# A change to a kernel

A Trainium2 kernel in Tile for eight cores. Each change is traced through the code before it is run; then its result is given, and at the end why.

## The inputs

From the reference program:

~~~python
D_MODEL = 1024
BATCH = 1
SEQ = 256
DEPTH = 1
D_MIX = D_MODEL
ATTN_WIDTH = D_MIX // 2
CONV_WIDTH = D_MIX - ATTN_WIDTH
N_HEADS = 8
HEAD_DIM = ATTN_WIDTH // N_HEADS
CONV_KERNEL = 31
MOBA_BLOCK = 256
MOBA_TOPK = 3
Q_CHUNK = 64
ROPE_THETA = 10000.0
D_FF = -(-8 * D_MODEL // (3 * 256)) * 256
EPS = 1e-6
D_IN = 3 * ATTN_WIDTH + 2 * CONV_WIDTH
kernel_name = "hymba_conformer_moba_swiglu"
_drawn_inputs = setup_float32
def setup_float32(seed: int = 0) -> dict:
    key = jax.random.key(0)
    ks = jax.random.split(key, 16)
    f32 = jnp.float32
    L = DEPTH
    def nrm(k, shape, scale):
        return jax.random.normal(k, shape, f32) * scale
    return {
        "x": jax.random.normal(ks[0], (BATCH, SEQ, D_MODEL), f32),
        "norm1_g": 1.0 + nrm(ks[1], (L, D_MODEL), 0.02),
        "w_in": nrm(ks[2], (L, D_MODEL, D_IN), D_MODEL ** -0.5),
        "glu_b": nrm(ks[3], (L, 2 * CONV_WIDTH), 0.02),
        "q_norm_g": 1.0 + nrm(ks[4], (L, HEAD_DIM), 0.02),
        "k_norm_g": 1.0 + nrm(ks[5], (L, HEAD_DIM), 0.02),
        "dw_w": nrm(ks[6], (L, CONV_KERNEL, CONV_WIDTH), CONV_KERNEL ** -0.5),
        "dw_b": nrm(ks[7], (L, CONV_WIDTH), 0.02),
        "conv_ln_g": 1.0 + nrm(ks[8], (L, CONV_WIDTH), 0.02),
        "conv_ln_b": nrm(ks[9], (L, CONV_WIDTH), 0.02),
        "w_out": nrm(ks[10], (L, D_MIX, D_MODEL), D_MIX ** -0.5),
        "norm2_g": 1.0 + nrm(ks[11], (L, D_MODEL), 0.02),
        "w_gate": nrm(ks[12], (L, D_MODEL, D_FF), D_MODEL ** -0.5),
        "w_up": nrm(ks[13], (L, D_MODEL, D_FF), D_MODEL ** -0.5),
        "w_down": nrm(ks[14], (L, D_FF, D_MODEL), D_FF ** -0.5),
    }
def setup_float32(seed=0):
    import zlib
    import numpy as np
    out = dict(_drawn_inputs(seed))
    spreads = {}
    factors = {'norm1_g': 4.977,
     'glu_b': 6.43,
     'q_norm_g': 8.0,
     'k_norm_g': 8.0,
     'dw_b': 9.299,
     'conv_ln_g': 19.186,
     'conv_ln_b': 19.161,
     'norm2_g': 4.096}
    for name, (base, spread) in spreads.items():
        noise = np.random.default_rng([zlib.crc32(name.encode()), seed]).standard_normal(out[name].shape)
        drawn = base * np.exp(spread * noise) if base else spread * noise
        out[name] = __import__('jax').numpy.asarray(drawn.astype(out[name].dtype))
    for name, factor in factors.items():
        out[name] = (out[name] * factor).astype(out[name].dtype)
    return out
def setup_inputs():
    return {k: jnp.asarray(v).astype(jnp.bfloat16) for k, v in setup_float32(0).items()}
~~~

## The kernel

This version passes the check below.

~~~python
import numpy as np
from concourse import mybir
import concourse.bass as bass
F32 = mybir.dt.float32
BF = mybir.dt.bfloat16
ALU = mybir.AluOpType
ACTF = mybir.ActivationFunctionType
AX = mybir.AxisListType
G = [list(range(8))]
ALLAX = ("core_a", "core_b", "hbm")
def input_shard_spec():
    return {
        "w_out": (None, None, ALLAX),
        "w_gate": (None, None, ALLAX),
        "w_up": (None, None, ALLAX),
        "w_down": (None, None, ALLAX),
        "dw_w": (None, None, ALLAX),
        "dw_b": (None, ALLAX),
        "conv_ln_g": (None, ALLAX),
        "conv_ln_b": (None, ALLAX),
        "norm2_g": (None, ALLAX),
    }
def _consts():
    pos = np.arange(256, dtype=np.float32)
    inv = (10000.0 ** (-np.arange(0, 64, 2, dtype=np.float32) / 64)).astype(np.float32)
    ang = pos[:, None] * inv[None, :]
    cos, sin = np.cos(ang), np.sin(ang)
    tab = np.stack([cos, -sin, sin], 1).reshape(2, 128, 3, 32).transpose(1, 0, 2, 3)
    return tab.reshape(128, 192)
def kernel(tc, ins, outs):
    nc = tc.nc
    cs_d = nc.inline_tensor(_consts(), name="c_cs")
    x = ins["x"][0]
    out = outs[0][0]
    w_in = ins["w_in"][0]
    sync = mybir.DependencyInfo(mybir.DependencyClass.Sync, mybir.DependencyReason.DATA)
    def after(later, earlier):
        tc.add_manual_dep(later.ins, earlier.ins.name, sync, reason="load placement")
    with tc.sbuf_pool(name="sb", bufs=1) as sb, tc.psum_pool(name="ps", bufs=1) as ps, \
            nc.allow_non_contiguous_dma(reason="column slices"):
        T = lambda shape, dt, name: sb.tile(shape, dt, name=name)
        def P(shape, dt, name, tag):
            return ps.tile(shape, dt, name=name, tag=tag, bufs=4 if tag == "mm" else 2)
        stg = T([128, 8, 4], F32, "stg")
        SP = ((0, 64), (64, 64), (128, 128))
        mix = [T([128, 8, n], BF, f"mix{q}") for q, (_, n) in enumerate(SP)]
        h2 = [T([128, 8, 128], BF, f"h2_{t}") for t in range(2)]
        s2g = [T([128, 8, 1], F32, f"s2g{t}") for t in range(2)]
        ag = [[T([128, w, 128], BF, f"ag{t}{f}") for f, w in enumerate((8, 8, 6))] for t in range(2)]
        y = [T([128, 8, 128], BF, f"y{t}") for t in range(2)]
        shared = [stg] + s2g + mix + h2 + ag[0] + ag[1] + y
        xh = [T([128, 2, 512], BF, f"xh{c}") for c in range(2)]
        g1n = T([8, 128], BF, "g1n")
        win = [T([128, 8, 64], BF, f"win{b}") for b in range(5)]
        cs = T([128, 192], F32, "cs")
        gqk = T([128, 2, 64], BF, "gqk")
        dwn = T([31, 64], BF, "dwn")
        glun = T([2, 64], BF, "glun")
        dwbn = T([1, 64], BF, "dwbn")
        lnn = T([2, 64], BF, "lnn")
        g2n = T([1, 128], BF, "g2n")
        x_own = T([128, 2, 128], BF, "x_own")
        wout = T([128, 8, 128], BF, "wout")
        wg = T([128, 8, 352], BF, "wg")
        wu = T([128, 8, 352], BF, "wu")
        wd = T([128, 22, 128], BF, "wd")
        xr = x.rearrange("(t p) f -> p t f", p=128)
        wv = w_in.rearrange("(k p) (b f) -> p k b f", p=128, f=512)
        with tc.manual_schedule(), \
                tc.collective(replica_groups=G, shared_outs=[t[:] for t in shared], sems=15) as cc:
            sem_st, *sem_q, sem_y0, sem_y1 = cc.sems
            sem_m, sem_h, sem_s, sem_f = sem_q[0:3], sem_q[3:6], sem_q[6:8], sem_q[8:12]
            def loads(items):
                done, todo, group = {}, [], []
                for k, (eng, tile, o, i) in enumerate(items):
                    if not isinstance(eng, tuple):
                        if group:
                            done[(s, 16 * len(group))] = group
                        s, group = tc.alloc_semaphore(f"ld_{tile.name}"), []
                    group.append(tile[:])
                    todo.append((eng[0] if isinstance(eng, tuple) else eng, o, i, s))
                done[(s, 16 * len(group))] = group
                with tc.tile_critical(done=done):
                    for eng, o, i, s in todo:
                        eng.dma_start(out=o, in_=i).then_inc(s, 16)
            def gather(dst, src, sem, pattern="R p f -> S p R f", **sizes):
                inc = cc.remote_dma_broadcast_einops(dst, src, remote_sem=sem, repeat=pattern, strict_dest=False,
                                                      sizes=sizes or None)
                cc.wait_inc(sem, inc, acquire=[dst])
            dum = T([128, 512], BF, "dum")
            nc.vector.memset(dum[:], 0.0)
            junk = T([1, 4], F32, "junk")
            nc.scalar.preload_act_table(ACTF.Exp)
            nc.scalar.dma_start(out=g1n[:], in_=ins["norm1_g"][0].rearrange("(k f) -> k f", f=128))
            for c in range(2):
                nc.sync.dma_start(out=xh[c][:], in_=xr[:, :, c * 512:(c + 1) * 512])
            nc.sync.dma_start(out=dwn[:], in_=ins["dw_w"][0])
            apid = nc.scalar.partition_id()
            for b in (4, 3):
                nc.scalar.dma_start(out=win[b][:], in_=wv[:, :, b, bass.ds(apid * 64, 64)])
            spid = nc.sync.partition_id()
            glu2 = ins["glu_b"][0].rearrange("(u f) -> u f", u=2)[:, bass.ds(spid * 64, 64)]
            wl = [(nc.sync, win[b], win[b][:], wv[:, :, b, bass.ds(spid * 64, 64)]) for b in range(3)]
            nc.sync.dma_start(out=glun[:], in_=glu2)
            nc.sync.dma_start(out=win[0][:], in_=wv[:, :, 0, bass.ds(spid * 64, 64)])
            loads(wl[1:2] + [((nc.sync,), dwbn, dwbn[:], ins["dw_b"][:, :])] + wl[2:3])
            nc.sync.dma_start(out=g2n[:], in_=ins["norm2_g"][:, :])
            for i, n in enumerate(("conv_ln_g", "conv_ln_b")):
                nc.sync.dma_start(out=lnn[i:i + 1, :], in_=ins[n][:, :])
            onesf = T([128, 128], F32, "ones")
            nc.gpsimd.memset(onesf[:], 1.0)
            ident = T([128, 128], BF, "ident")
            nc.gpsimd.affine_select(out=ident[:], in_=onesf[:], pattern=[[-1, 128]], compare_op=ALU.is_equal,
                                    fill=0.0, base=0, channel_multiplier=1)
            nc.gpsimd.dma_start(out=cs[:], in_=cs_d[:, :])
            for i, n in enumerate(("q_norm_g", "k_norm_g")):
                nc.gpsimd.dma_start(out=gqk[:, i, :], in_=ins[n][0].partition_broadcast(128))
            mask = T([128, 256], BF, "mask")
            nc.vector.memset(mask[:], 0.0)
            nc.gpsimd.affine_select(out=mask[:, 128:256], in_=mask[:, 0:128], pattern=[[-1, 128]],
                                    compare_op=ALU.is_ge, fill=-1e30, base=0, channel_multiplier=1)
            hsh = T([128, 288], BF, "hsh")
            nc.vector.memset(hsh[:, 0:30], 0.0)
            nc.vector.memset(hsh[:, 285:288], 0.0)
            mhalf = T([128, 4], F32, "mhalf")
            nc.vector.memset(mhalf[:], -0.5)
            onecb = T([128, 1], BF, "onecb")
            nc.vector.memset(onecb[:], 1.0)
            onesr = T([1, 128], BF, "onesr")
            nc.vector.memset(onesr[:], 1.0)
            identf = T([128, 128], F32, "identf")
            nc.vector.tensor_copy(identf[:], ident[:])
            ident2 = T([128, 64], BF, "ident2")
            for h in range(2):
                hs = slice(64 * h, 64 * h + 64)
                nc.vector.tensor_copy(ident2[hs, :], ident[hs, hs])
            part512 = T([128, 64], F32, "part512")
            nc.vector.memset(part512[:], 1.0 / 512)
            eps8 = T([128, 8], F32, "eps8")
            nc.vector.memset(eps8[:], 1e-6 / 8)
            warm = [0]
            def dummies(n, wp=None, tag="sm"):
                if wp is None:
                    warm[0] += 1
                    wp = P([128, 512], F32, f"warm{warm[0]}", tag)[:]
                for _ in range(n):
                    nc.tensor.matmul(wp, lhsT=dum[:, 0:128], rhs=dum[:], start=True, stop=True)
            nc.sync.dma_start(out=x_own[:], in_=xr[:, :, bass.ds(spid * 128, 128)])
            wov = ins["w_out"][0].rearrange("(s r p) f -> s p r f", s=2, p=64)
            for s in range(2):
                nc.sync.dma_start(out=wout[64 * s:64 * s + 64], in_=wov[s])
            wgv = ins["w_gate"][0].rearrange("(k p) f -> p k f", p=128)
            wuv = ins["w_up"][0].rearrange("(k p) f -> p k f", p=128)
            for k in (0, 4):
                nc.sync.dma_start(out=wg[:, k:k + 4], in_=wgv[:, k:k + 4])
            w0 = P([128, 512], F32, "w0", "mm")[:]
            dummies(5, w0)
            ssx = T([128, 2, 2], F32, "ssx")
            sqj = T([128, 2, 512], BF, "sqj")
            sqk = T([128, 2, 512], BF, "sqk")
            def squares(c):
                nc.scalar.activation(out=sqj[:, c], in_=xh[c][:, 0, :], func=ACTF.Square, scale=1.0 / 32,
                                     accum_out=ssx[:, 0, c:c + 1])
                nc.vector.scalar_tensor_tensor(out=sqk[:, c], in0=xh[c][:, 1, :], scalar=1.0 / 1024, in1=xh[c][:, 1, :],
                                               op0=ALU.mult, op1=ALU.mult, accum_out=ssx[:, 1, c:c + 1])
            g1p = P([128, 8], BF, "g1p", "sm")
            nc.tensor.transpose(g1p[:], g1n[:], ident[0:8, 0:8])
            sc1 = T([128, 8], F32, "sc1")
            xgT = T([128, 8, 256], BF, "xgT")
            xts = {}
            def xT(k):
                xts[k] = P([128, 2, 128], BF, f"xt{k}", {2: "sm", 3: "mm", 4: "mm", 5: "mm", 7: "sm"}.get(k, "xt"))[:]
                for t in range(2):
                    nc.tensor.transpose(xts[k][:, t, :], xh[k // 4][:, t, (k % 4) * 128:(k % 4) * 128 + 128], ident[:])
            def xev(k, eng):
                src = xts[k].rearrange("p t f -> p (t f)")
                if eng == "v":
                    nc.vector.tensor_scalar(out=xgT[:, k, :], in0=src, scalar1=sc1[:, k:k + 1], scalar2=None,
                                            op0=ALU.mult)
                else:
                    nc.scalar.activation(out=xgT[:, k, :], in_=src, func=ACTF.Copy, scale=sc1[:, k:k + 1])
            v1t = P([128, 16], F32, "v1t", "sm")
            v1p = v1t[:]
            squares(0)
            nc.vector.tensor_copy(sc1[:], g1p[:])
            xT(0)
            dummies(1, w0)
            xT(1)
            xT(2)
            xev(0, "v")
            squares(1)
            xT(3)
            xev(1, "v")
            msx = T([128, 2], F32, "msx")
            nc.vector.scalar_tensor_tensor(out=msx[:], in0=ssx[:, :, 0], scalar=1e-6, in1=ssx[:, :, 1], op0=ALU.add,
                                           op1=ALU.add)
            rsx = T([128, 2], F32, "rsx")
            nc.gpsimd.tensor_tensor(out=rsx[:], in0=msx[:], in1=mhalf[:, 0:2], op=ALU.pow)
            xT(4)
            xT(5)
            for h in range(2):
                hs = slice(64 * h, 64 * h + 64)
                nc.tensor.matmul(v1t[hs, :], lhsT=dwn[:], rhs=ident[0:31, h:h + 31:2], start=True, stop=True)
            sc2 = T([128, 16], F32, "sc2")
            xev(2, "s")
            xev(3, "s")
            nc.vector.tensor_copy(sc2[:], v1p)
            dg = T([128, 16, 64], BF, "dg")
            nc.gpsimd.tensor_tensor(out=dg[:], in0=ident2[:].unsqueeze(1).to_broadcast([128, 16, 64]),
                                    in1=sc2[:].unsqueeze(2).to_broadcast([128, 16, 64]), op=ALU.mult)
            xT(6)
            xT(7)
            xev(4, "v")
            xev(5, "s")
            xev(6, "v")
            xev(7, "s")
            rbp = P([128, 128], F32, "rbp", "sm")
            rbc = T([128, 128], F32, "rbc")
            ga = {u: P([128, 128], F32, f"ga{u}", "mm")[:] for u in (4, 3)}
            for u in (4, 3):
                for k in range(8):
                    for t in range(2):
                        nc.tensor.matmul(ga[u][64 * t:64 * t + 64, :], lhsT=win[u][:, k, :],
                                         rhs=xgT[:, k, t * 128:(t + 1) * 128], start=(k == 0), stop=(k == 7))
                if u == 4:
                    for t in range(2):
                        nc.tensor.matmul(rbp[64 * t:64 * t + 64, :], lhsT=rsx[:, t:t + 1].to_broadcast([128, 64]),
                                         rhs=identf[:], start=True, stop=True)
                    v1q = P([128, 2], F32, "v1q", "sm")
                    for h in range(2):
                        nc.tensor.matmul(v1q[64 * h:64 * h + 64, :], lhsT=glun[:], rhs=ident[0:2, 0:2], start=True,
                                         stop=True)
            nc.vector.tensor_copy(rbc[:], rbp[:])
            glc = T([128, 2], F32, "glc")
            nc.scalar.mul(glc[:], v1q[:], 0.5)
            hgg, hglua = glc[:, 1:2], glc[:, 0:1]
            gsv = T([128, 128], F32, "gsv")
            nc.vector.tensor_tensor(out=gsv[:], in0=ga[4], in1=rbc[:], op=ALU.mult)
            th = T([128, 128], F32, "th")
            nc.scalar.activation(out=th[:], in_=gsv[:], func=ACTF.Tanh, scale=0.5, bias=hgg)
            asv = T([128, 128], F32, "asv")
            nc.vector.tensor_tensor(out=asv[:], in0=ga[3], in1=rbc[:], op=ALU.mult)
            as2 = T([128, 128], F32, "as2")
            nc.vector.tensor_scalar(out=as2[:], in0=asv[:], scalar1=0.5, scalar2=hglua, op0=ALU.mult, op1=ALU.add)
            for t, o in ((0, 30), (1, 157)):
                hs = slice(64 * t, 64 * t + 64)
                nc.vector.scalar_tensor_tensor(out=hsh[hs, o:o + 128], in0=th[hs], scalar=1.0, in1=as2[hs],
                                               op0=ALU.add, op1=ALU.mult)
            nc.vector.tensor_copy(hsh[64:128, 29:157], hsh[0:64, 30:158])
            nc.vector.tensor_copy(hsh[0:64, 158:286], hsh[64:128, 157:285])
            At = T([128, 2, 4, 32], F32, "At")
            Bt = T([128, 2, 2, 2, 32], F32, "Bt")
            tabs = cs[:, 0:192].rearrange("p (t c d) -> p t c d", t=2, c=3)
            g4 = gqk.rearrange("p i (s d) -> p (i s) d", s=2)
            nc.gpsimd.tensor_tensor(out=At[:], in0=tabs[:, :, 0, :].unsqueeze(2).to_broadcast([128, 2, 4, 32]),
                                    in1=g4.unsqueeze(1).to_broadcast([128, 2, 4, 32]), op=ALU.mult)
            for s in range(2):
                nc.gpsimd.tensor_tensor(out=Bt[:, :, :, s, :],
                                        in0=tabs[:, :, 1 + s, :].unsqueeze(2).to_broadcast([128, 2, 2, 32]),
                                        in1=gqk[:, :, 32 - 32 * s:64 - 32 * s].unsqueeze(1).to_broadcast([128, 2, 2, 32]),
                                        op=ALU.mult)
            qk = P([128, 2, 2, 64], F32, "qk", "mm")[:]
            for i in range(2):
                for t in range(2):
                    for k in range(8):
                        nc.tensor.matmul(qk[:, t, i, :], lhsT=xgT[:, k, t * 128:(t + 1) * 128], rhs=win[i][:, k, :],
                                         start=(k == 0), stop=(k == 7))
            v2p = P([128, 4], F32, "v2p", "sm")
            nc.tensor.matmul(v2p[64:128, 0:2], lhsT=lnn[:], rhs=ident[0:2, 0:2], start=True, stop=True)
            nc.tensor.matmul(v2p[:, 3:4], lhsT=g2n[:], rhs=ident[0:1, 0:1], start=True, stop=True)
            cv = [P([128, 64], F32, f"cv{t}", "xt")[:] for t in range(2)]
            for t in range(2):
                nc.tensor.matmul(cv[t], lhsT=onesr[:], rhs=dwbn[:], start=True, stop=False)
                for j in range(16):
                    nc.tensor.matmul(cv[t], lhsT=hsh[:, 2 * j + 128 * t:2 * j + 128 * t + 128], rhs=dg[:, j, :],
                                     start=False, stop=(j == 15))
            sq2 = T([128, 4, 64], F32, "sq2")
            nc.scalar.activation(out=sq2[:], in_=qk.rearrange("p t i d -> p (t i) d"), func=ACTF.Square)
            ssq = T([128, 2, 2], F32, "ssq")
            nc.vector.tensor_reduce(out=ssq[:].rearrange("p i t -> p t i"),
                                    in_=sq2[:].rearrange("p (t i) d -> p t i d", t=2), axis=AX.X, op=ALU.add)
            m1 = T([128, 2, 2, 64], F32, "m1")
            nc.vector.tensor_tensor(out=m1[:].rearrange("p t i d -> p t (i d)"),
                                    in0=qk.rearrange("p t i d -> p t (i d)"),
                                    in1=At[:].rearrange("p t a d -> p t (a d)"), op=ALU.mult)
            y4 = T([128, 2, 2], F32, "y4")
            nc.vector.scalar_tensor_tensor(out=y4[:], in0=msx[:].unsqueeze(1).to_broadcast([128, 2, 2]), scalar=64e-6,
                                           in1=ssq[:], op0=ALU.mult, op1=ALU.add)
            m2 = T([128, 2, 2, 2, 32], F32, "m2")
            qkh = qk.rearrange("p t i (s d) -> p t i s d", s=2)
            for s_ in range(2):
                nc.vector.tensor_tensor(out=m2[:, :, :, s_, :], in0=qkh[:, :, :, 1 - s_, :], in1=Bt[:, :, :, s_, :],
                                        op=ALU.mult)
            r4 = T([128, 2, 2], F32, "r4")
            nc.gpsimd.tensor_tensor(out=r4[:, 1, :], in0=y4[:, 1, :], in1=mhalf[:, 0:2], op=ALU.pow)
            rk = T([128, 2, 64], F32, "rk")
            qkb = T([128, 2, 2, 64], BF, "qkb")
            m2f = m2[:].rearrange("p t i s d -> p t i (s d)")
            nc.gpsimd.tensor_tensor(out=rk[:], in0=m1[:, :, 1, :], in1=m2f[:, :, 1, :], op=ALU.add)
            nc.gpsimd.tensor_tensor(out=r4[:, 0, :], in0=y4[:, 0, :], in1=mhalf[:, 2:4], op=ALU.pow)
            hln = T([128, 2], F32, "hln")
            nc.scalar.mul(hln[64:128, :], v2p[64:128, 0:2], 0.5)
            g2 = T([128, 1], F32, "g2")
            nc.scalar.copy(g2[:], v2p[:, 3:4])
            s4 = T([128, 2, 2], F32, "s4")
            csq = T([128, 2, 64], F32, "csq")
            cvs = T([128, 2, 64], F32, "cvs")
            for t in range(2):
                nc.vector.scalar_tensor_tensor(out=cvs[:, t, :], in0=cv[t], scalar=1.0, in1=part512[:], op0=ALU.mult,
                                               op1=ALU.mult, accum_out=s4[:, 0, t:t + 1])
                if t == 0:
                    nc.vector.tensor_tensor(out=qkb[:, :, 0, :], in0=m1[:, :, 0, :], in1=m2f[:, :, 0, :], op=ALU.add)
                sti = nc.vector.scalar_tensor_tensor(out=csq[:, t, :], in0=cvs[:, t, :], scalar=512.0, in1=cvs[:, t, :],
                                               op0=ALU.mult, op1=ALU.mult, accum_out=s4[:, 1, t:t + 1])
            v_ps = P([128, 2, 64], F32, "v_ps", "mm")
            for t in range(2):
                for k in range(8):
                    nc.tensor.matmul(v_ps[:, t, :], lhsT=xgT[:, k, t * 128:(t + 1) * 128], rhs=win[2][:, k, :],
                                     start=(k == 0), stop=(k == 7))
            gather(stg[:], s4[:].rearrange("p a t -> p (a t)"), sem_st)
            ld = nc.sync.dma_start(out=wu[:, 0:4], in_=wuv[:, 0:4])
            after(ld, sti)
            nc.sync.dma_start(out=wu[:, 4:8], in_=wuv[:, 4:8])
            wdv = ins["w_down"][0].rearrange("(p j) f -> p j f", j=22)
            nc.sync.dma_start(out=wd[:, 0:8], in_=wdv[:, 0:8])
            for t in range(2):
                nc.vector.tensor_scalar(out=qkb[:, t, 1, :], in0=rk[:, t, :], scalar1=r4[:, 1, t:t + 1], scalar2=8.0,
                                        op0=ALU.mult, op1=ALU.mult)
            qkT = [T([64, 256], BF, f"qkT{i}") for i in range(2)]
            s_ps = [P([128, 256], F32, f"s{t}", "mm") for t in range(2)]
            for i in range(2):
                tq = P([64, 256], BF, f"tq{i}", "sm")
                for t in range(2):
                    nc.tensor.transpose(tq[:, t * 128:(t + 1) * 128], qkb[:, t, i, :], ident[:])
                if i == 0:
                    nc.scalar.copy(qkT[i][:], tq[:])
                else:
                    nc.vector.tensor_copy(qkT[i][:], tq[:])
            for t in range(2):
                n = 128 * (t + 1)
                nc.tensor.matmul(s_ps[t][:, 0:n], lhsT=ident[:], rhs=mask[:, 256 - n:256], start=True, stop=False)
            for t in range(2):
                n = 128 * (t + 1)
                nc.tensor.matmul(s_ps[t][:, 0:n], lhsT=qkT[0][:, t * 128:(t + 1) * 128], rhs=qkT[1][:, 0:n],
                                 start=False, stop=True)
            v_sb = T([128, 2, 64], BF, "v_sb")
            for t in range(2):
                nc.scalar.activation(out=v_sb[:, t, :], in_=v_ps[:, t, :], func=ACTF.Copy, scale=rsx[:, t:t + 1])
            dummies(5, tag="mm")
            nm = T([128, 2], F32, "nm")
            bs = T([128, 2], F32, "bs")
            smx = T([128, 2], F32, "smx")
            rc = T([128, 2], F32, "rc")
            pe = T([128, 3, 128], BF, "pe")
            pev = lambda tl, t: tl[:, t:2 * t + 1, :].rearrange("p b f -> p (b f)")
            def rowmax(t):
                nc.vector.tensor_reduce(out=nm[:, t:t + 1], in_=s_ps[t][:, 0:128 * (t + 1)], axis=AX.X, op=ALU.max,
                                        negate=True)
            def expo(t):
                nc.vector.tensor_tensor(out=bs[:, t:t + 1], in0=nm[:, t:t + 1], in1=r4[:, 0, t:t + 1], op=ALU.mult)
                nc.scalar.activation(out=pev(pe, t), in_=s_ps[t][:, 0:128 * (t + 1)], func=ACTF.Exp,
                                     scale=r4[:, 0, t:t + 1], bias=bs[:, t:t + 1], accum_out=smx[:, t:t + 1])
            mus = T([128, 4], F32, "mus")
            nv = T([128, 2], F32, "nv")
            ve = T([128, 2], F32, "ve")
            rl = T([128, 2], F32, "rl")
            nc.vector.tensor_reduce(out=mus[:], in_=stg[:].rearrange("p r a -> p a r"), axis=AX.X, op=ALU.add)
            nc.vector.tensor_tensor(out=nv[:], in0=mus[:, 0:2], in1=mus[:, 0:2], op=ALU.mult)
            nc.vector.scalar_tensor_tensor(out=ve[:], in0=mus[:, 2:4], scalar=1e-6, in1=nv[:], op0=ALU.add,
                                           op1=ALU.subtract)
            nc.gpsimd.tensor_tensor(out=rl[:], in0=ve[:], in1=mhalf[:, 0:2], op=ALU.pow)
            rowmax(0)
            rowmax(1)
            expo(0)
            expo(1)
            z = T([128, 2, 64], BF, "z")
            zA = P([128, 2, 128], F32, "zA", "sm")
            zB = P([128, 2, 128], F32, "zB", "sm")
            drc = T([128, 2, 128], BF, "drc")
            pt = T([128, 3, 128], BF, "pt")
            tz = T([128, 2, 128], F32, "tz")
            yh = T([128, 2, 128], F32, "yh")
            co = T([128, 2, 128], BF, "co")
            at_sb = T([64, 2, 128], BF, "at_sb")
            H = slice(64, 128)
            def zT(t):
                for zz in (zA, zB):
                    nc.tensor.matmul(zz[64:128, t, :], lhsT=z[:, t, :], rhs=ident[:], start=True, stop=True)
            def tanh(t):
                nc.scalar.activation(out=tz[H, t, :], in_=zA[H, t, :], func=ACTF.Tanh, scale=hln[H, 0:1],
                                     bias=hln[H, 1:2])
            def affine(t):
                nc.vector.tensor_scalar(out=yh[H, t, :], in0=zB[H, t, :], scalar1=hln[H, 0:1], scalar2=hln[H, 1:2],
                                        op0=ALU.mult, op1=ALU.add)
            def conv_out(t):
                return nc.vector.scalar_tensor_tensor(out=co[H, t, :], in0=tz[H, t, :], scalar=1.0, in1=yh[H, t, :],
                                                      op0=ALU.add, op1=ALU.mult)
            def recip(t):
                nc.vector.reciprocal(rc[:, t:t + 1], smx[:, t:t + 1])
            def recip_diag(t):
                nc.vector.tensor_scalar(out=drc[:, t, :], in0=ident[:], scalar1=rc[:, t:t + 1], scalar2=None,
                                        op0=ALU.mult)
            def probs(t):
                ptp = P([128, t + 1, 128], F32, f"ptp{t}", "mm")
                for b in range(t + 1):
                    nc.tensor.matmul(ptp[:, b, :], lhsT=pe[:, t + b, :], rhs=drc[:, t, :], start=True, stop=True)
                return ptp
            for t in range(2):
                nc.vector.tensor_scalar(out=z[:, t, :], in0=cv[t], scalar1=mus[:, t:t + 1],
                                        scalar2=rl[:, t:t + 1], op0=ALU.subtract, op1=ALU.mult)
            zT(0)
            recip(0)
            recip_diag(0)
            ptp0 = probs(0)
            tanh(0)
            affine(0)
            nc.vector.tensor_copy(pt[:, 0:1, :], ptp0[:])
            recip(1)
            conv_out(0)
            recip_diag(1)
            zT(1)
            at0 = P([64, 128], F32, "attn0", "mm")[:]
            nc.tensor.matmul(at0, lhsT=v_sb[:, 0, :], rhs=pt[:, 0, :], start=True, stop=True)
            ptp1 = probs(1)
            dummies(2, tag="mm")
            nc.scalar.copy(at_sb[:, 0, :], at0)
            tanh(1)
            nc.scalar.copy(pt[:, 1:3, :], ptp1[:])
            affine(1)
            conv_out(1)
            at1 = P([64, 128], F32, "attn1", "mm")[:]
            nc.tensor.matmul(at1, lhsT=v_sb[:, 0, :], rhs=pt[:, 1, :], start=True, stop=False)
            nc.tensor.matmul(at1, lhsT=v_sb[:, 1, :], rhs=pt[:, 2, :], start=False, stop=True)
            nc.vector.tensor_copy(at_sb[:, 1, :], at1)
            def pos(tile, q):
                p0, n = SP[q]
                return tile[:, p0 // 128, p0 % 128:p0 % 128 + n]
            def mix_send(q, conv):
                src = pos(co[H] if conv else at_sb, q)
                inc = cc.remote_dma_broadcast_einops(mix[q][H if conv else slice(0, 64)], src, remote_sem=sem_m[q],
                                                     repeat="R p f -> S p R f", strict_dest=False)
                if not conv:
                    cc.wait_inc(sem_m[q], 2 * inc, acquire=[mix[q][:]])
            mix_send(0, True)
            mix_send(0, False)
            mix_send(1, True)
            mix_send(1, False)
            mix_send(2, True)
            mix_send(2, False)
            nc.scalar.activation(out=junk[:, 1:2], in_=tz[64:65, 1, 0:1], func=ACTF.Silu)
            x2g = T([128, 2, 128], BF, "x2g")
            x2s = T([128, 2, 128], BF, "x2s")
            x2b = T([128, 2, 128], BF, "x2b")
            xo = [P([128, n], F32, f"xo{q}", "mm")[:] for q, (_, n) in enumerate(SP)]
            s2 = T([128, 2], F32, "s2")
            def part(q):
                p0, n = SP[q]
                return slice(p0 % 128, p0 % 128 + n), p0 // 128
            def norm2(t):
                sp2 = P([128, 1], F32, f"sp2{t}", "sm")
                nc.tensor.matmul(sp2[:], lhsT=x2s[:, t, :], rhs=onecb[:], start=True, stop=True)
                op = nc.scalar.copy(s2[:, t:t + 1], sp2[:])
                gather(s2g[t][:], s2[:, t:t + 1], sem_s[t])
                return op
            x2n = T([128, 2, 128], F32, "x2n")
            def project(q):
                nc.tensor.matmul(xo[q], lhsT=x_own[:, part(q)[1], :], rhs=ident[:, part(q)[0]], start=True, stop=False)
                for r in range(8):
                    nc.tensor.matmul(xo[q], lhsT=wout[:, r, :], rhs=mix[q][:, r, :], start=False, stop=(r == 7))
                nc.vector.tensor_scalar(out=pos(x2g, q), in0=xo[q], scalar1=g2[:], scalar2=None, op0=ALU.mult)
                gather(h2[part(q)[1]][:, :, part(q)[0]], pos(x2g, q), sem_h[q])
                nc.scalar.activation(out=pos(x2s, q), in_=xo[q], func=ACTF.Square)
            project(0)
            project(1)
            dummies(2)
            norm2(0)
            for q in range(2):
                nc.scalar.copy(pos(x2b, q), xo[q])
            project(2)
            nc.scalar.copy(pos(x2b, 2), xo[2])
            def residual(t):
                xn = P([128, 128], F32, f"xn{t}", "mm" if t else "sm")
                nc.tensor.matmul(xn[:], lhsT=x2b[:, t, :], rhs=ident[:], start=True, stop=True)
                nc.scalar.copy(x2n[:, t, :], xn[:])
            FF = ((0, 8), (8, 8), (16, 6))
            gup, agi = {}, {}
            sil = T([128, 2, 352], F32, "sil")
            act = T([128, 2, 352], BF, "act")
            actT = T([128, 2, 3, 128], BF, "actT")
            wq = [w.rearrange("p k (q j) -> p k q j", j=22) for w in (wg, wu)]
            r2 = T([128, 2], F32, "r2")
            def gu(t, c, a, mid=None):
                j0, w = FF[c]
                gup[t, c, a] = P([128, 512], F32, f"gu{t}{c}{a}", "mm" if c else "xt")[:, 0:16 * w].rearrange(
                    "p (q j) -> p q j", j=w)
                for r in range(8):
                    nc.tensor.matmul(gup[t, c, a], lhsT=h2[t][:, r, :], rhs=wq[a][:, r, :, j0:j0 + w],
                                     start=(r == 0), stop=(r == 7))
                    if r == 5 and mid:
                        mid()
            def piece(t, f):
                j0, w = FF[f]
                fs = slice(16 * j0, 16 * (j0 + w))
                o, a = (v[:, t, fs].rearrange("p (q j) -> p q j", j=w) for v in (sil, act))
                nc.scalar.activation(out=o, in_=gup[t, f, 0], func=ACTF.Silu, scale=r2[:, t:t + 1])
                nc.vector.scalar_tensor_tensor(out=a, in0=gup[t, f, 1], scalar=r2[:, t:t + 1],
                                               in1=o, op0=ALU.mult, op1=ALU.mult)
            def turn(t, f):
                j0, w = FF[f]
                m = 16 * w
                tp = P([128, 128], BF, f"tp{t}{f}", "sm")
                nc.tensor.transpose(tp[0:m, :], act[:, t, 16 * j0:16 * (j0 + w)], ident[:])
                nc.vector.tensor_copy(actT[0:m, t, f, :], tp[0:m, :])
                sem = sem_f[0] if t == 0 else sem_f[1 + f]
                agi[sem] = agi.get(sem, 0) + cc.remote_dma_broadcast_einops(
                    ag[t][f][:], actT[0:m, t, f, :], remote_sem=sem, repeat="R (q j) f -> S (R q) j f",
                    sizes=dict(q=16, j=w), strict_dest=False)
                if (t, f) == (0, 2):
                    cc.wait_inc(sem, agi[sem], acquire=[a[:] for a in ag[0]])
                elif t == 1:
                    cc.wait_inc(sem, agi[sem], acquire=[ag[t][f][:]])
            def down(t, f, mid=None):
                if f == 0:
                    dn[t] = P([128, 128], F32, f"dn{t}", "xt")[:]
                j0, w = FF[f]
                for j in range(w):
                    if j == 3 and mid:
                        mid()
                    nc.tensor.matmul(dn[t], lhsT=ag[t][f][:, j, :], rhs=wd[:, j0 + j, :], start=(j0 + j == 0),
                                     stop=(j0 + j == 21))
            dn = {}
            ob = T([128, 2, 128], BF, "ob")
            ms2 = T([128, 2], F32, "ms2")
            ms8 = T([128, 2, 8], F32, "ms8")
            def row_scale(t):
                nc.vector.scalar_tensor_tensor(out=ms8[:, t, :], in0=s2g[t][:].rearrange("p r o -> p (r o)"),
                                               scalar=1.0 / 1024, in1=eps8[:], op0=ALU.mult, op1=ALU.add,
                                               accum_out=ms2[:, t:t + 1])
                nc.gpsimd.tensor_tensor(out=r2[:, t:t + 1], in0=ms2[:, t:t + 1], in1=mhalf[:, 0:1], op=ALU.pow)
            def late():
                s2i = norm2(1)
                ld = nc.sync.dma_start(out=wd[:, 8:22], in_=wdv[:, 8:22])
                after(ld, s2i)
            residual(0)
            row_scale(0)
            gu(0, 0, 0)
            gu(0, 0, 1, late)
            piece(0, 0)
            row_scale(1)
            gu(0, 1, 0)
            gu(0, 1, 1)
            piece(0, 1)
            gu(0, 2, 0, lambda: turn(0, 0))
            gu(0, 2, 1)
            turn(0, 1)
            piece(0, 2)
            gu(1, 0, 0)
            turn(0, 2)
            gu(1, 0, 1)
            piece(1, 0)
            gu(1, 1, 0)
            gu(1, 1, 1, lambda: turn(1, 0))
            piece(1, 1)
            gu(1, 2, 0)
            gu(1, 2, 1)
            turn(1, 1)
            piece(1, 2)
            down(0, 0)
            down(0, 1, lambda: turn(1, 2))
            residual(1)
            down(0, 2)
            nc.vector.tensor_tensor(out=ob[:, 0, :], in0=dn[0], in1=x2n[:, 0, :], op=ALU.add)
            gather(y[0][:], ob[:, 0, :], sem_y0)
            nc.sync.dma_start(out=out[0:128, :], in_=y[0][:].rearrange("p r f -> p (r f)"))
            for f in range(3):
                down(1, f)
            nc.vector.tensor_tensor(out=ob[:, 1, :], in0=dn[1], in1=x2n[:, 1, :], op=ALU.add)
            gather(y[1][:], ob[:, 1, :], sem_y1)
            nc.sync.dma_start(out=out[128:256, :], in_=y[1][:].rearrange("p r f -> p (r f)"))
~~~

## The check

Each version is built for the chip and then run in the instruction-level simulator with its race detector on. The run must end, and the outputs must be finite and agree with the reference within bounds. A version can fail by a data race, a semaphore race, a deadlock, NaN or inf, wrong values, a read of memory that it has not written, or a refusal by the build. The simulator fills memory that was never written with NaN and refuses most reads of bytes that still belong to an earlier tile. Tile gives a tile its slot at its first write; tiles of one tag take their slots in the order in which the code first writes them, while other ready work may be reordered; a deadlock over slots is found when the kernel is built. The race detector takes semaphore waits and drains, with what follows from them, as order. Queue order serves between TensorE's matmuls and transposes, except in the row-tile case below; on another engine it does not order a compute instruction's write after an earlier compute instruction's read, whatever the distance. It also counts as data races, when nothing orders them, two engines on one PSUM bank and 32-partition quadrant, reads included; two matmuls from different row tiles of one tiling mode into one bank and quadrant; and two Pool instructions in which different Q7 cores both read or both write the same 16 partitions, the cores being counted from each operand's start partition. A wait on an engine's compute instruction covers its earlier compute instructions. Most reads of SBUF or PSUM bytes last written under another tensor's name are refused, padding included.

## Change 1, to the kernel above

~~~diff
--- before.py
+++ after.py
@@ -1,6 +1,7 @@
 import numpy as np
 from concourse import mybir
 import concourse.bass as bass
+from concourse.replica_groups import get_cc_xor_peer_info
 F32 = mybir.dt.float32
 BF = mybir.dt.bfloat16
 ALU = mybir.AluOpType
@@ -570,10 +571,19 @@
             residual(1)
             down(0, 2)
             nc.vector.tensor_tensor(out=ob[:, 0, :], in0=dn[0], in1=x2n[:, 0, :], op=ALU.add)
-            gather(y[0][:], ob[:, 0, :], sem_y0)
-            nc.sync.dma_start(out=out[0:128, :], in_=y[0][:].rearrange("p r f -> p (r f)"))
             for f in range(3):
                 down(1, f)
             nc.vector.tensor_tensor(out=ob[:, 1, :], in0=dn[1], in1=x2n[:, 1, :], op=ALU.add)
-            gather(y[1][:], ob[:, 1, :], sem_y1)
-            nc.sync.dma_start(out=out[128:256, :], in_=y[1][:].rearrange("p r f -> p (r f)"))
+            sem_y = (sem_y0, sem_y1)
+            for arm in tc.SwitchCoreId([mybir.EngineType.Pool], n=128):
+                rank = arm.logical % 8
+                base = arm.logical - rank
+                to = get_cc_xor_peer_info(arm.logical, rank)
+                total = sum(bin(get_cc_xor_peer_info(base + r, r).peer_dma_mask).count("1") for r in range(8))
+                for t in range(2):
+                    cc.remote_dma(y[t][:, rank, :], ob[:, t, :], remote_sem=sem_y[t], pid=to.peer_pid,
+                                  routing_id=to.peer_routing_id, dma_engine_mask=to.peer_dma_mask)
+                    if rank == 0:
+                        cc.wait_inc(sem_y[t], total, acquire=[y[t][:]])
+            for t in range(2):
+                nc.sync.dma_start(out=out[128 * t:128 * t + 128, :], in_=y[t][:].rearrange("p r f -> p (r f)"))
~~~

### Trace

**Step 1. The hunks.**
- Hunk 1 adds an import of `get_cc_xor_peer_info`. It touches no memory.
- Hunk 2a drops `gather(y[0][:], ob[:, 0, :], sem_y0)` and the store of `out[0:128, :]` that followed it. These touched `y[0]`, `sem_y0` and `out`.
- Hunk 2b drops the same pair for `y[1]`, `sem_y1` and `out[128:256, :]`.
- Hunk 2c adds a switch on the core id for Pool, with 128 arms. Each arm makes two `cc.remote_dma` calls from `ob[:, t, :]` to `y[t][:, rank, :]`. A `cc.wait_inc` stands under `if rank == 0`.
- Hunk 2d adds two stores after the switch, from `y[t]` to `out[128 * t:128 * t + 128, :]`. No pool tag, PSUM bank or tile shape changes.

**Step 2. What the removed lines did on each core.** `gather` calls `cc.remote_dma_broadcast_einops(dst, src, ..., repeat="R p f -> S p R f", ...)` and then, unconditionally, `cc.wait_inc(sem, inc, acquire=[dst])`. Its pattern names a sender axis and a receiver axis, so each core received eight blocks of 128 columns. Each core waited for them, and its own store then read a full `[128, 8, 128]` tile. Two things go with the removed pair: the remote writes into `y[t]` on all eight cores, and the wait on all eight cores.

**Step 3. Who receives now.** The call is `to = get_cc_xor_peer_info(arm.logical, rank)`, with `rank = arm.logical % 8`. The function body is not printed. Its name and arguments say that the peer is the core id xored with the second argument.
- First arm: logical 0, rank 0, peer 0 ^ 0 = 0.
- A middle arm: logical 5, rank 5, peer 5 ^ 5 = 0.
- Last arm of the group: logical 7, rank 7, peer 7 ^ 7 = 0.
- For a higher group, logical 13 has rank 5 and base 8, and its peer is 13 ^ 5 = 8, the group's base.

Every core therefore sends to the rank 0 core of its group. Core r fills column block r there, so core 0 gets blocks 0 to 7 of both `y[0]` and `y[1]`.

**Step 4. Does the wait on core 0 count the right total?** `total` adds `bin(get_cc_xor_peer_info(base + r, r).peer_dma_mask).count("1")` over r = 0 to 7. Each term has the same arguments as the sending arm of core `base + r`, and that arm passes the same mask as `dma_engine_mask`. The Trainium skill's DMA page says that each participating engine's last descriptor is a strongly ordered +1, landing after that engine's data. If each masked engine posts one, eight senders together post exactly `total`. How `remote_dma` posts increments for a mask is not printed, so the match is plausible and not proved. The two semaphores are separate, one for each `t`, so increments for one `t` cannot fill the other's count.

**Step 5. Is `ob` ready, and are the shapes legal?** `ob[:, 0, :]` and `ob[:, 1, :]` are written by VectorE adds before the switch. Both are read inside the arms, so the dependency is traced in program order. The source is `[128, 128]` BF and so is the destination slice `y[t][:, rank, :]`. Both are SBUF, and `y` is in `shared`. No SBUF space is added. The PSUM neighbours are unaffected: `down(1, f)` uses `dn[1]` under tag `xt`, in the same order of first writes as before. Moving the `t = 0` send later costs time only.

**Step 6. Can the switch hang?** Only Pool is listed, and the wait sits in the rank 0 arm. The senders on ranks 1 to 7 wait on none of core 0's sends in the switch. Core 0 waits only for eight sends, its own among them, and each sender issues them unconditionally. The printed lines contain no cycle. The 16 arms with rank 0 are exclusive, and only the arm of the running core executes.

**Step 7. What do cores 1 to 7 read afterwards?** The final loop stands outside the switch and has no condition: `nc.sync.dma_start(out=out[128 * t:128 * t + 128, :], in_=y[t][:].rearrange("p r f -> p (r f)"))`. On core 5, who writes `y[0]` before this read?
- The declaration `y = [T([128, 8, 128], BF, f"y{t}") ...]` writes nothing.
- No memset names `y`.
- The removed gathers were its only writers.
- The new `remote_dma` on core 5 names `y[t][:, 5, :]` as its destination, but the pid is that of core 0, so the bytes land there.
- No other core targets core 5, by step 3.

All 8 blocks of 128 columns on 128 partitions, in both tiles, are thus unwritten on core 5, and the same holds on cores 1, 2, 3, 4, 6 and 7. The pool has `bufs=1` and each name has its own tile, so no earlier tile's data stands in for them. The simulator's fill there is NaN, and 256 rows of 1024 values would be copied to `out`.

**Step 8. Could something shield that read?** The acquire of `y[t]` appears only in rank 0 arms, so on the other cores nothing is waited for and nothing arrives. Even if Tile counts that acquire as the tile's write when tracing, no bytes move on the seven cores. A checker that looked at core 0's copy alone, and allowed a plain DMA to read unwritten bytes, would see correct results. The printed lines do not say that only core 0's output counts, and the check lists a read of unwritten memory as a failure in itself.

**Step 9. Core 0's own store.** It reads `y[t]` after the switch, and the acquire with `total` covers all eight blocks. A race there would need the count in step 4 to be wrong. That remains a smaller doubt.

**Step 10. Weighing.** The certain finding is that seven of the eight cores store `y[0]` and `y[1]` without any write to them. It occurs on every schedule. The read comes before any output is compared, so the forecast is a read of never-written memory, with NaN in the output as the neighbouring form of the same fault. The main route to a pass is a check confined to core 0 that tolerates such DMA reads. The increment count is the lesser risk.

Verdict before the run: it reads memory that it has not written, or goes out of bounds (chance of passing: 33 in 100).

### Result

The version read memory that it had not written, or went out of bounds.

~~~text
concourse.bass_interp.WorkerFailure: Worker process crashed during simulation: 2 (exit code 1), 3 (exit code 1), 4 (exit code 1), 5 (exit code 1), 6 (exit code 1), 7 (exit code 1), 8 (exit code 1)
Worker 2 raised RuntimeError: Attempt to read data for sbuf tensor y0_114 (id: 20) accessed memory that's uninitialized
(The other workers' errors are in this exception's `raised`, and on stderr.)
~~~

## Trying a fix

Step 7 found this fault: `y0_114` is `y[0]`, and the seven crashed workers, 2 to 8, match cores 1 to 7, likely numbered from 1. The store must run only where the eight blocks arrive, so it belongs under `rank == 0`, on Pool, the only engine that the switch lists.

~~~diff
--- before.py
+++ after.py
@@ -586,4 +586,6 @@
                     if rank == 0:
                         cc.wait_inc(sem_y[t], total, acquire=[y[t][:]])
-            for t in range(2):
-                nc.sync.dma_start(out=out[128 * t:128 * t + 128, :], in_=y[t][:].rearrange("p r f -> p (r f)"))
+                if rank == 0:
+                    for t in range(2):
+                        nc.gpsimd.dma_start(out=out[128 * t:128 * t + 128, :],
+                                            in_=y[t][:].rearrange("p r f -> p (r f)"))
~~~

Both stores now run only in the arms that announce `total` on `sem_y[t]` and acquire `y[t]`, so each waits for its eight blocks, and cores 1 to 7 no longer read `y`. Core 0 issues both sends before its stores, and no peer waits on it. The larger risk is that the check compares every core's `out`, which seven cores now leave unwritten. A DMA inside a switch arm is a smaller one. Chance of passing: 66 in 100.

The patched version passed the check.

The run confirms that storing only on the rank 0 core cures the fault, and that the check accepts `out` left unwritten on the other seven cores. It does not test a chip, on which the patched version was not run. The sends and `total` stay as the change made them. The patch gives up the Sync queue: both stores now sit on Pool, behind the sends. Storing on every core would instead need sends to every core.

## Why change 1 failed

The deciding rule, no read of unwritten bytes, comes from the check and the message. Before the change each core's `gather` brought it all eight blocks. A `cc.wait_inc` in one arm only declares a count: a store after the join waits for the largest total, and the join pads the other arms, so it is released there with no bytes landed.

On a chip the seven cores would store stale SBUF bytes to `out`. Whether that spoils the result depends on whether those copies are used or shared, which no printed line settles (not run).

The trace in hindsight. Step 7 decided it, and it holds.

Step 6 is false in "the wait sits in the rank 0 arm": `cc.wait_inc` executes nothing there, and the store after the join carries the wait. Step 8 is false in "on the other cores nothing is waited for": after the join they wait for the largest total, which the join pads, so the wait is met though nothing arrives.

Step 3 rested on the unprinted peer function and step 4 on unprinted increment behaviour. The patched version keeps the same peers and `total` and passes, which settles both in the simulator for the eight cores that ran. Step 8's doubt is settled too: the read was refused, and the patched version passes while storing only on rank 0 cores.

To carry over. When an all-core gather becomes a send to one core, list which cores still read the destination afterwards, and check that each one receives all the bytes that it reads; a count declared in one arm and padded at the join releases a reader on the other cores without filling its buffer.
